# A change to a kernel

A Trainium2 kernel in raw Bass. Each change is traced through the code before it is run; then its result is given, and at the end why.

## The inputs

From the reference program:

~~~python
D_MODEL = 2048
BATCH = 1
SEQ = 256
DEPTH = 2
D_MIX = D_MODEL
HEAD_DIM = 128
N_HEADS_A = 8
N_HEADS_B = 8
D_A = N_HEADS_A * HEAD_DIM
D_B = N_HEADS_B * HEAD_DIM
IDX_HEADS = 16
IDX_DIM = 64
TOPK_MAX = 256
Q_BLOCK = 128
RET_CHUNK = 128
N_BUCKETS = 32
MAX_EXACT = 16
MAX_DISTANCE = 128
ROPE_BASE = 10000.0
EPS = 1e-6
IN_SIZES = (D_A, HEAD_DIM, HEAD_DIM, D_A, IDX_HEADS * IDX_DIM, IDX_DIM, IDX_HEADS, D_B, D_B, D_B, D_B)
N_IN = 2 * D_A + 2 * HEAD_DIM + IDX_HEADS * IDX_DIM + IDX_DIM + IDX_HEADS + 4 * D_B
DEPTH_2 = 1
PLE_DIM = 256
D_CONV = D_MODEL // 2
CONV_K = 3
D_REC = D_MODEL // 2
HG_HEAD_DIM = 128
HG_HEADS = D_REC // HG_HEAD_DIM
HG_VDIM = D_REC // HG_HEADS
CHUNK = 64
LB_FLOOR = 1e-30
IN_SPLITS = [D_CONV, D_CONV, D_CONV, D_CONV,
             D_REC, D_REC, D_REC, D_REC,
             D_MODEL, D_MODEL]
IN_COLS = sum(IN_SPLITS)
_drawn_inputs = setup_inputs
def setup_inputs(seed=0):
    out = dict(first_inputs(seed))
    for name, value in second_inputs(seed + 1).items():
        if name != "x":
            out[name + "_2"] = value
    return out
def setup_inputs(seed=0):
    import zlib
    import numpy as np
    out = dict(_drawn_inputs(seed))
    spreads = {}
    factors = {'q_norm_gain': 8.0,
     'k_norm_gain': 8.0,
     'ret_norm_gain': 4.968,
     'norm_mix_g_2': 4.236,
     'hg_norm_g_2': 64.0,
     'ple_norm_g_2': 64.0,
     'final_norm_g_2': 7.743,
     'p_2': 8.0,
     'w_ple_gate_2': 8.0,
     'w_ple_proj_2': 8.0}
    for name, (base, spread) in spreads.items():
        noise = np.random.default_rng([zlib.crc32(name.encode()), seed]).standard_normal(out[name].shape)
        drawn = base * np.exp(spread * noise) if base else spread * noise
        out[name] = __import__('jax').numpy.asarray(drawn.astype(out[name].dtype))
    for name, factor in factors.items():
        out[name] = (out[name] * factor).astype(out[name].dtype)
    return out
~~~

## The kernel

This version passes the check below. Parts that the changes do not touch are left out, as marked.

~~~python
from contextlib import ExitStack, contextmanager
import math
import numpy as np
import concourse.bass as bass
from concourse import mybir
F32 = mybir.dt.float32
F32R = mybir.dt.float32r
BF16 = mybir.dt.bfloat16
I32 = mybir.dt.int32
U8 = mybir.dt.uint8
ALU = mybir.AluOpType
ACT = mybir.ActivationFunctionType
AX = mybir.AxisListType.X
ds = bass.ds
P = 128
D = 2048
S = 256
M = S // P
KT = D // P
DEPTH = 2
HD = 128
NH = 8
# ... lines 23 to 45 left out
C_ID = 0
C_MASK = C_ID + P
# ... lines 48 to 56 left out
V1 = {"b_mod": (0, 96), "norm_gain": (96, 32)}
# ... lines 58 to 64 left out
KPG = P // NB
# ... lines 66 to 102 left out
class Seen:
    def __init__(self, eng, sem, start=0):
        self.eng, self.sem, self.n, self.i, self.per, self.base = eng, sem, start, None, 0, 0
    def next(self, more=1):
        self.n += more
        return self.n + self.base if self.i is None else self.i * self.per + (self.base + self.n)
    def skip(self, n):
        self.n += n
    def ahead(self, n):
        v = self.next(n)
        self.n -= n
        return v
@contextmanager
def loop(eng, turns, per):
    with eng.Fori(0, turns) as i:
        for s, n in per.items():
            s.i, s.per, s.base, s.n = i, n, s.n, 0
        yield i
        for s, n in per.items():
# ... lines 122 to 125 left out
def build(nc, x, c, positions, rel_bias, norm_gain, w_mod, b_mod, w_in, q_norm_gain, k_norm_gain, ret_norm_gain,
# ... lines 127 to 129 left out
    with ctx:
# ... lines 131 to 144 left out
        vcol = sb("vcol", [P, P + NV2])
        modc = sb("modc", [P, DEPTH * 48])
# ... lines 147 to 156 left out
        ident = kst[:, C_ID:C_ID + P]
        maskt = kst[:, C_MASK:C_MASK + 2 * P]
        eps = kst[:, C_EPS:C_EPS + 1]
        ones = kst[:, C_MASK + P:C_MASK + P + 1]
# ... lines 161 to 184 left out
        def v1(n, i=0, k=1):
            return vcol[:, V1[n][0] + i:V1[n][0] + i + k]
        def v2(n, i=0, k=1):
            return vcol[:, P + V2[n][0] + i:P + V2[n][0] + i + k]
# ... lines 189 to 216 left out
        def level_views(dst, src, levels_of=range(LEVELS)):
            for n in levels_of:
                h = 64 >> n
                dv, sv = (a.rearrange("p (n two t) -> p n two t", two=2, t=h) for a in (dst[:, n, :], src))
                yield (n, (dv[:, :, 0, :], sv[:, :, 0, :]), (dv[:, :, 1, :], sv[:, :, 1, :]),
                       sv[:, :, 0, h - 1:h].broadcast_to([P, S // (2 * h), h]))
        def of_layer(l):
            return lambda k: (one(acol, l * KT + k), one(modc, l * 48 + k))
# ... lines 225 to 229 left out
        tps = ctx.enter_context(nc.psum_tensor("tps", [P, 2, CH], F32))
        sps = ctx.enter_context(nc.psum_tensor("sps", [P, 2, CH], F32))
# ... lines 232 to 258 left out
        mod_summed = sem("mod_summed")
        mod_ready = sem("mod_ready")
        mod_taken = sem("mod_taken")
# ... lines 262 to 363 left out
        p_hi = sem("p_hi")
        p_lo = sem("p_lo")
# ... lines 366 to 394 left out
            return (wb2 if j < 2 else wa2)[:, 4 * (j % 2):4 * (j % 2) + 4, ds(col, n)]
        REC, GATES = 4096, 8192
        W2_PARTS = [(REC, 2), (REC + 1024, 4), (REC + 3072, 2), (GATES, 8)]
        CG, BG, XA, ZA = 0, 1024, 2048, 3072
        CONV_PAIRS = [(CG, BG), (XA, ZA), (CG + CH, XA + CH), (BG + CH, ZA + CH)]
        def slots_of_chunks():
            plan, item, piece = [{}, {}], 0, 8 * 4
            for l in range(DEPTH):
                for k in range(0 if l else FRONT, NCH + 5):
                    rows, mods = [], {}
                    for j in range(4):
                        rows.append(item % RAW)
                        item += 1
                        if 2 * j + 1 in PIECES[l].get(k, ()):
                            mods[2 * j + 1] = piece // 8, piece % 8, item % RAW
                            item, piece = item + 1, piece + 1
                    plan[l][k] = rows, mods
# ... lines 412 to 433 stand in the diff
        @block.sync
        def _(sp):
            free = Seen(sp, raw_read)
            def mod_pair(i, j):
                slot = (10 * i + j) % RAW
                sp.wait_ge(raw_read, free.next(2))
                for b in range(2):
                    sp.dma_start(raw[:, slot, :, :].rearrange("p (k a) n -> p k a n", a=2)[:, :, b, :],
                                 wm[0][:, 2 * j:2 * j + 2, b * D + i * CH:b * D + (i + 1) * CH])\
                      .then_inc(raw_landed[slot], 16)
            def vector_rows(name, ap, done):
                o, k = V2[name]
                sp.dma_start(xn[o:o + k, 0, 0, :], ap.rearrange("l (k p) -> (l k) p", p=P)).then_inc(done, 16)
            sp.dma_start(kst[:, :], consts).then_inc(s_const, 16)
            vector_rows("c", c, s_c)
            for j in range(2):
                mod_pair(0, j)
            sp.dma_start(xres[:, :, :], x_rows).then_inc(s_x, 16)
            sp.dma_start(vcol[0:96, 0:P], b_mod.rearrange("l (k p) -> (l k) p", p=P)).then_inc(s_vec, 16)
            sp.dma_start(vcol[96:128, 0:P], norm_gain.rearrange("l (k p) -> (l k) p", p=P)).then_inc(s_vec, 16)
# ... lines 454 to 461 left out
            def pieces(src, col, n, width=CH, kts=4):
                for j in range(RAW):
                    sp.wait_ge(raw_read, free.next(2))
                    sp.dma_start(raw[:, j, 0:kts, 0:width], src(j, col, width)).then_inc(raw_landed[j], 16)
            def land_pair(slot, src):
                sp.wait_ge(raw_read, free.next(2))
                sp.dma_start(raw[:, slot, :, :].rearrange("p (k a) n -> p k (a n)", a=2), src).then_inc(raw_landed[slot], 16)
            def land(slot, src, width=CH):
                sp.wait_ge(raw_read, free.next(2))
                sp.dma_start(raw[:, slot, :, 0:width], src).then_inc(raw_landed[slot], 16)
# ... lines 472 to 509 left out
        def _(pe):
            pe.sem_inc(split_used, SPL)
            pe.sem_inc(turned, 2)
            pe.sem_inc(mod_summed, 2)
# ... lines 514 to 519 left out
            def layer_pair(p):
# ... lines 521 to 524 left out
                for e in range(2):
                    for m in range(M):
                        o, col = e * S + m * P, (2 * p + e) * P
                        tr = pe.transpose(tps[:, p % 2, o:o + P], xl[:, m, col:col + P], ident)
                    tr.then_inc(turned, 1)
            def layer_ready(x):
                if x < 6:
                    layer_pair(x + 2)
                if x < 8:
                    t_lo.skip(2)
                    pe.wait_ge(turn_lo, t_lo.ahead(2))
            def gemm(turns, halves, group, width=CH, side=None, side_per=None, at=None,
# ... lines 537 to 539 left out
                def last_by_rows(n):
                    buf = (n // group + base) % 2
                    for m in range(M):
                        for x, (slot, kts) in enumerate(halves[n:]):
                            if m == 0:
                                pe.wait_ge(raw_read, lo.next(reads))
                            for u, kt in enumerate(kts):
# ... lines 547 to 550 left out
                                mm = pe.matmul(o, lo_m, w_hi[:, slot, u, 0:width], start=False,
                                               stop=x == 3 and u == len(kts) - 1)
                            if m == 1:
                                mm.then_inc(split_used, 1)
                        if m == 0:
                            mm.then_inc(first_rows, 1)
                def body(t, first):
                    for x, (slot, kts) in enumerate(halves):
# ... lines 559 to 561 left out
                            continue
                        buf = (x // group + base) % 2
                        if ready and first:
                            ready(x)
                        if x % group == 0:
                            pe.wait_ge(acc_taken, taken.next())
                        pe.wait_ge(raw_read, lo.next(reads))
                        for u, kt in enumerate(kts):
                            for m in range(M):
                                hi_m, lo_m = (a[:, kt, m * P:(m + 1) * P] for a in (ht_hi, ht_lo))
                                start, stop = x % group == 0 and u == 0, x % group == group - 1 and u == len(kts) - 1
                                o = acc[:, buf, m, 0:width]
                                pe.matmul(o, hi_m, w_hi[:, slot, u, 0:width], start=start, stop=False)
                                pe.matmul(o, hi_m, w_lo[:, slot, u, 0:width], start=False, stop=False)
                                mm = pe.matmul(o, lo_m, w_hi[:, slot, u, 0:width], start=False, stop=stop)
                        mm.then_inc(split_used, 1)
                        if at:
                            l, k = at[0], at[1] + x // 8
# ... lines 580 to 591 stand in the diff
                if turns == 1:
                    body(0, True)
                elif side:
                    body(0, True)
                    with loop(pe, turns - 1, {**per, **(side_per or {})}) as i:
                        body(i + 1, False)
                else:
                    with loop(pe, turns, per) as i:
                        body(i, False)
            def chunk_halves(n):
                return [(h % SPL, (2 * h, 2 * h + 1)) for h in range(8)] * n
            early = [0]
            def early_pair(p, source, wait):
                if p == 0:
                    early[0] = t_lo.n
                wait(p)
                for e in range(2):
                    pe.wait_ge(turn_lo, t_lo.ahead(0))
                    for m in range(M):
                        o = e * S + m * P
                        tr = pe.transpose(tps[:, p % 2, o:o + P], source(2 * p + e, m), ident)
                tr.then_inc(turned, 2)
                t_lo.skip(2)
            def early_side(at, source, wait):
                def side(t, x, first):
                    if at < x <= at + 6:
                        early_pair(x - at - 1, source, wait)
                return side
            def late_side(source, wait):
                def side(t, x, first):
                    if x == 3 or x == 4:
                        early_pair(x + 3, source, wait)
                return side
            def early_ready(x):
                if x < 8:
                    pe.wait_ge(turn_lo, early[0] + 2 * x + 4)
            def x_columns(k, m):
                return xres[:, m, k * P:(k + 1) * P]
            pe.wait_ge(s_const, 16)
            pe.wait_ge(s_c, 16)
# ... lines 632 to 646 stand in the diff
                w, g0 = (S, 2 * n) if n < 16 else (P, 4 * (n - 16))
                b_t = bucket_b[:, 0:S] if n < 16 else bucket_b[:, S:S + P]
                for e in range(CH // w):
                    at = P * (g0 + e)
                    mm = pe.matmul(key_cols[:, e * w:(e + 1) * w], key_pick[:, at:at + P], b_t, start=True, stop=True)
                mm.then_inc(keys_spread, 1)
            def look_up(n):
                if n % 4 == 0 and n:
                    pe.wait_ge(bias_ready, n // 4)
                pe.wait_ge(onehot_ready, n + 1)
                w = S if n < 16 else P
                for e in range(CH // w):
                    for m in range(w // P):
                        c = (n % 4 * (CH // w) + e) * KPG * NH + m * S
                        mm = pe.matmul(bias_cols[:, c:c + KPG * NH], onehot[:, n % 2, e * w + m * P:e * w + (m + 1) * P],
                                       rb_diag, start=True, stop=True)
                mm.then_inc(onehot_used, 1)
# ... lines 664 to 676 left out
            def pair_sums():
                pe.wait_ge(mod_taken, m_taken.next())
                m_taken.skip(1)
                pe.wait_ge(mod_ready, m_ready.next())
                for b in range(2):
                    for j in range(4):
                        mm = pe.matmul(tps[:, 1, 4 * b + j:4 * b + j + 1], macc[:, b, 0, j * P:(j + 1) * P], ones,
                                       start=True, stop=True)
                mm.then_inc(mod_summed, 2)
            def turn_rows(k):
# ... lines 687 to 689 left out
                for e in range(2):
                    for m in range(M):
                        o = e * S + m * P
                        tr = pe.transpose(tps[:, 0, o:o + P], xs[:, m, (k + e) * P:(k + e + 1) * P], ident)
                tr.then_inc(xt_turned, 1)
            def quarter_half(i, g, h):
                if g == 0:
                    t_lo.skip(2)
                    pe.wait_ge(turn_lo, t_lo.ahead(2))
                pe.wait_ge(raw_read, lo.next())
                slot = 2 * g + h
                for u in range(2):
                    kt = 4 * i + 2 * h + u
                    for m in range(M):
# ... lines 704 to 707 left out
                        mm = pe.matmul(o, lo_m, w_hi[:, slot, u, :], start=False, stop=kt == KT - 1)
                mm.then_inc(split_used, 1)
# ... lines 710 to 713 left out
            pe.transpose(tps[:, 0, 0:P], vcol[:, 0:P], ident)
            pe.transpose(tps[:, 0, P:P + NV2], xn[0:NV2, 0, 0, :], ident[0:NV2, 0:NV2]).then_inc(vec_turned, 1)
# ... lines 716 to 738 left out
            def index_queries(g):
                for b in range(2):
                    for m in range(M):
                        o = QI + (2 * g + b) * P
                        tr = pe.transpose(tps[:, 0, b * S + m * P:b * S + (m + 1) * P], proj[:, m, o:o + P], ident)
                tr.then_inc(qi_turned, 1)
            def index_dots(b):
                for e in range(2):
                    pe.wait_ge(dots_used, dots.next())
                    r = slice(64 * e, 64 * e + 64)
                    pe.matmul(sps[:, e, 0:P], qt[r, b, 0:P], kit[r, 0:P], start=True, stop=True)
                    pe.matmul(sps[:, e, P:P + S], qt[r, b, P:S], kit[r, :], start=True,
                              stop=True).then_inc(dots_ready, 1)
            def index_start(t, x, first):
                if x == 12:
                    pe.wait_ge(acc_taken, taken.ahead(1))
                    pe.wait_ge(k_ready, kr.next())
                    for m in range(M):
                        tr = pe.transpose(tps[:, 0, m * P:(m + 1) * P], xn[:, 0, m, :], ident)
                    tr.then_inc(k_turned, 1)
                if x == 14:
                    pe.wait_ge(kt_ready, ktt.next())
                    index_queries(0)
            def index(t, x, first):
                if x % 2 == 0:
                    k = x // 2
                    if k % 2 == 0:
                        pe.wait_ge(qit_ready, qit.next())
                    index_dots(k % 2)
                    if k % 2 and k < 7:
# ... lines 769 to 774 stand in the diff
                    gate_columns(l)
                if x == 10:
                    if l == 0:
                        pe.wait_ge(gate_rows, gt.next())
                    pe.wait_ge(k_ready, kr.next())
                    for m in range(M):
                        tr = pe.transpose(tps[:, 0, S + m * P:S + (m + 1) * P], xn[:, 1, m, :], ident)
                    tr.then_inc(k_turned, 1)
            def heads(t, x, first):
                if first and x == 0:
                    pe.wait_ge(kt_ready, ktt.next())
                    pe.wait_ge(mod_taken, m_taken.ahead(1))
                if x % 8 == 5:
                    pe.wait_ge(mod_taken, m_taken.ahead(1))
                if t == 2 and x == 3:
                    gate_columns(1)
                if t == 2 and x == 5:
                    pe.wait_ge(gate_rows, gt.next())
                for b in range(2):
                    if x % 8 == 0:
                        pe.wait_ge(qn_ready, qn.next())
                        for m in range(M):
                            tr = pe.transpose(tps[:, b, m * P:(m + 1) * P], xn[:, b, m, :], ident)
                        tr.then_inc(qn_turned, 1)
# ... lines 799 to 804 left out
                    if x % 8 == 5:
                        pe.wait_ge(probs_ready, prb.next())
                        for n in range(3):
                            tr = pe.transpose(tps[:, b, n * P:(n + 1) * P], lg[:, b, n * P:(n + 1) * P], ident)
                        tr.then_inc(probs_turned, 1)
# ... lines 810 to 816 left out
            def retention(l, u):
# ... lines 818 to 828 left out
                if u < 16 and n == 0:
                    pe.wait_ge(mod_taken, m_taken.ahead(1))
                for b in range(2):
                    h = 2 * p + b
                    if u < 16 and n == 0:
                        pe.wait_ge(rot_done, rd.next())
                        for w, col in enumerate((QB, KB)):
                            for m in range(M):
                                tr = pe.transpose(tps[:, b, w * S + m * P:w * S + (m + 1) * P],
                                                  proj[:, m, col + h * HD:col + (h + 1) * HD], ident)
                        tr.then_inc(rqk_turned, 1)
                    if u < 16 and n == 2:
                        if p == 0:
                            pe.wait_ge(y_ready, yr.ahead(2))
# ... lines 843 to 847 left out
            def gated_outputs(l):
                def wait(p):
                    if p == 0:
                        pe.wait_ge(y_ready, yr.ahead(2))
# ... lines 852 to 863 left out
            def embedding_turned(t, x, first):
                if x == 11:
                    pe.wait_ge(p_landed, 16)
                    for k in range(2):
                        for m in range(M):
                            o = k * S + m * P
                            tr = pe.transpose(tps[:, 0, o:o + P], p_in[:, m, k * P:(k + 1) * P], ident)
                    tr.then_inc(p_turned, 1)
            def next_layer(t, x, first):
                if x == 2:
                    pe.wait_ge(mod_taken, m_taken.ahead(1))
                    layer_pair(0)
                    layer_pair(1)
            for l in range(DEPTH):
                if l:
                    pe.wait_ge(mod_taken, m_taken.ahead(1))
# ... lines 880 to 887 left out
                if l == 0:
# ... lines 889 to 891 left out
                    pe.wait_ge(p_lo, 1)
# ... lines 893 to 901 left out
            def hgrn_scores(w):
# ... lines 903 to 918 left out
                for lv in range(3):
                    h = 64 >> lv
                    for m, c0 in enumerate(at):
                        for s0 in range(0, P, 2 * h):
                            for s in range(s0, s0 + h, 32):
                                n, t = min(h, 32), slice(s0 + h, s0 + 2 * h)
                                mm = pe.matmul(region[m][0][s:s + n, t], wk[:, lv, c0 + s:c0 + s + n],
                                               wk[:, lv, c0 + t.start:c0 + t.stop], start=True, stop=True)
                mm.then_inc(hg_a, 1)
# ... lines 928 to 934 left out
            def hgrn(t, x, first):
                g, n, c = 2 * t + x // 8, x % 8, x // 8
                begin = first and x < 8
                if n == 1:
                    pe.wait_ge(hg_in, hin.next())
                    for b in range(2):
                        for m in range(M):
                            tr = pe.transpose(tps[:, 0, b * S + m * P:b * S + (m + 1) * P], xn[:, b, m, :], ident)
                    tr.then_inc(hg_turned, 1)
# ... lines 944 to 954 left out
            def conv_turn(b, u=True, gate=True):
                pe.wait_ge(cv_in, cin.next())
                pe.wait_ge(cv_y, cy.next())
                for m in range(M):
                    if u:
                        tr = pe.transpose(tps[:, b, m * P:(m + 1) * P], xn[:, b, m, :], ident)
                    if gate:
                        tr = pe.transpose(tps[:, b, S + m * P:S + (m + 1) * P], lgc[:, b, m, :], ident)
                tr.then_inc(cv_turned, 1)
# ... lines 964 to 966 left out
            def conv_second(t, x, first):
                if x in (2, 3, 5, 6):
                    conv_turn((2, 3, 5, 6).index(x) % 2, gate=False)
                if 10 <= x < 14:
                    if x == 10:
                        pe.wait_ge(hg_y, 1 + NH)
                    for b in range(2):
                        col = 3072 + (2 * (x - 10) + b) * P
                        pe.wait_ge(cv_y, cy.ahead(1 + b))
                        pe.wait_ge(turn_lo, t_lo.next())
                        for m in range(M):
                            tr = pe.transpose(tps[:, b, m * P:(m + 1) * P], proj[:, m, col:col + P], ident)
                        tr.then_inc(turned, 1)
            def outputs_ready(x):
                if x < 4:
                    pe.wait_ge(turn_lo, t_lo.ahead(2) - 6 + 2 * x)
                else:
                    pe.wait_ge(ya_lo, 2 * x - 6)
            def last_gates(t, x, first):
                if first and (x == 1 or x == 3):
                    pe.wait_ge(turn_lo, t_lo.ahead(2))
                    for b in range(2):
                        conv_turn(b, u=False)
            for col, n in W2_PARTS:
# ... lines 991 to 993 left out
                elif col == REC:
# ... lines 995 to 1014 left out
        def _(act):
# ... lines 1016 to 1029 left out
            def link(ins):
                ins.then_inc(act_link, 1)
                act.wait_ge(act_link, linked.next())
            linked = Seen(act, act_link)
            def split(turns, nh, group, width=CH, halves=2, evac=None, side=None, side_per=None, at=None,
# ... lines 1035 to 1075 left out
                elif flush:
# ... lines 1077 to 1144 left out
            def steps(n, count):
                for j in range(n, n + count):
# ... lines 1147 to 1152 left out
                    act.activation(o, o, ACT.Relu, bias=ones, scale=-1.0).then_inc(onehot_ready, 1)
# ... lines 1154 to 1180 left out
            act.activation(vcol[:, 0:P], tps[:, 0, 0:P], ACT.Copy)
            act.activation(vcol[:, P + KT:P + NV2], tps[:, 0, P + KT:P + NV2], ACT.Copy).then_inc(vec_ready, 1)
# ... lines 1183 to 1215 left out
            def embedding_tiles(t, x, first):
                if x == 15:
                    act.wait_ge(p_turned, 1)
                    act.activation(pt_hi, tps[:, 0, :].rearrange("p (k t) -> p k t", t=S), ACT.Copy).then_inc(p_hi, 1)
# ... lines 1220 to 1251 left out
            for l in range(DEPTH):
# ... lines 1253 to 1282 left out
                def squares(a, z):
                    act.wait_ge(acc_taken, first_acc + (6 if a else 7))
                    for m in range(M):
# ... lines 1286 to 1288 left out
                        link(r)
# ... lines 1290 to 1531 left out
            at = slice(3 * CH, 4 * CH)
# ... lines 1533 to 1546 left out
        def _(dve):
            dve.sem_inc(raw_read, 8)
            dve.sem_inc(mod_taken, 1)
# ... lines 1550 to 1556 left out
            def link(ins):
                ins.then_inc(dve_link, 1)
                dve.wait_ge(dve_link, linked.next())
# ... lines 1560 to 1563 left out
            def split(turns, nh, group, width=CH, halves=2, evac=None, side=None, side_per=None, at=None,
# ... lines 1565 to 1571 left out
                def body(t, first):
                    for x in range(nh):
                        j = x // halves % RAW
                        if at:
                            here = at[0], at[1] + x // 8, x % 8
                            rows, mods = PLAN[here[0]][here[1]]
                            j = rows[x % 8 // 2]
                        pair = turning.get(x) if turning and first else None
                        if pair in (1, 5, 7):
                            layer_scaled(pair, scales)
                        dve.wait_ge(hi_ready, hi.next())
                        dve.tensor_tensor(w_lo[:, x % SPL, :, 0:width],
                                          raw[:, j, 2 * (x % halves):2 * (x % halves) + 2, 0:width],
                                          w_hi[:, x % SPL, :, 0:width].bitcast(F32), ALU.subtract)\
                           .then_inc(raw_read, 2 // halves)
                        own.skip(2 // halves)
                        if pair is not None:
                            if pair == 3:
                                layer_scaled(pair, scales)
                            layer_low(pair)
# ... lines 1592 to 1598 stand in the diff
                        if evac and x % group == min(3, group - 1) and not (first and x < group):
                            g = x // group - 1
                            take(t * gb + g, (g + base) % 2)
                        if first and prior and x == prior_at:
                            last, n, size = prior
                            dve.wait_ge(split_used, results.next(size))
                            last(n, 1 - base)
                        if side:
                            side(t, x, first)
                body(0, True)
                if turns > 1:
                    per = {hi: nh, results: nh if evac else 0, **(side_per or {})}
                    if evac in owners:
                        per.update(owners[evac])
                    per.update({s: 16 * nh // (RAW * halves) for s in m_land})
                    per[own] = nh
                    with loop(dve, turns - 1, per) as i:
                        body(i + 1, False)
                if not evac:
                    results.skip(turns * nh)
                elif flush:
# ... lines 1620 to 1626 left out
            def layer_scaled(p, scales):
                if p % 2:
# ... lines 1629 to 1631 left out
                    for e in range(2):
                        scale, bias = scales(2 * p + e)
                        r = dve.tensor_scalar(h32[:, p % 2, e, :], tps[:, p % 2, e * S:(e + 1) * S], scale, bias,
                                              ALU.mult, ALU.add)
# ... lines 1636 to 1641 left out
            def early_pair(p, gain=None):
                dve.wait_ge(turn_hi, t_hi.next(2))
                for e in range(2):
                    k = 2 * p + e
                    src, h, o = tps[:, p % 2, e * S:(e + 1) * S], ht_hi[:, k, :].bitcast(F32), ht_lo[:, k, :]
                    if gain and gain(k) is not None:
                        r = dve.scalar_tensor_tensor(o, src, gain(k), h, ALU.mult, ALU.subtract)
                    else:
                        r = dve.tensor_tensor(o, src, h, ALU.subtract)
# ... lines 1651 to 1662 left out
            link(dve.tensor_copy(pcol, pcol_i))
            for m in range(M):
                o, q = (slice(0, S), slice(0, S)) if m == 0 else (slice(S, 384), slice(P, S))
# ... lines 1666 to 1669 left out
            def buckets():
                dve.wait_ge(clip_ready, 1)
                dve.wait_ge(sign_used, NB - EXACT - 1)
                dve.scalar_tensor_tensor(bucket_b, sps[:, 1, 0:384], 0.5, bucket, ALU.mult, ALU.add).then_inc(buckets_ready, 1)
# ... lines 1674 to 1677 left out
            dve.wait_ge(vec_ready, 1)
            m_free, m_sum = Seen(dve, mod_summed), Seen(dve, mod_summed, 2)
            m_land = [Seen(dve, s) for s in raw_landed]
            own = Seen(dve, raw_read, 8)
            def mod_piece(n, q, slot):
                to = home(n)
                if q == 0:
                    dve.wait_ge(mod_summed, max(2 + 8, 2 * n))
                dve.wait_ge(raw_landed[slot], m_land[slot].next(16))
                for u in range(2):
                    src, c_col = raw[:, slot, 2 * u:2 * u + 2, :], v2("c", 2 * q + u)
                    if q == 0 and u == 0:
                        r = dve.tensor_scalar(to, src, c_col, None, ALU.mult)
                    else:
                        dve.wait_ge(raw_read, own.ahead(0))
                        r = dve.scalar_tensor_tensor(to, src, c_col, to, ALU.mult, ALU.add)
                    r.then_inc(raw_read, 1)
                    own.skip(1)
# ... lines 1696 to 1705 stand in the diff
                dve.wait_ge(squares_ready, sqr.next(8))
                dve.tensor_reduce(st[:, 0:2], st[:, 56:64].rearrange("p (m g) -> p m g", m=M), AX, ALU.add)\
                   .then_inc(row_summed, 1)
            def row_inverse():
                dve.wait_ge(root_ready, root.next())
                dve.reciprocal(st[:, 22:24], st[:, 2:4]).then_inc(rstd_ready, 1)
            def row_scale():
                row_sum()
                row_inverse()
            def row_steps(x):
                if x == 9:
                    row_sum()
                if x == 10:
                    row_inverse()
            def angles():
                for m in range(M):
                    r = dve.tensor_scalar(ang[:, m, :], kst[:, C_INV:C_INV + HD // 2], pcol[:, m:m + 1], None, ALU.mult)
                link(r)
                big = 1.5 * 2 ** 23
                link(dve.tensor_scalar(ang_n, ang, 1.0 / (2 * math.pi), big, ALU.mult, ALU.add))
                link(dve.tensor_scalar(ang_n, ang_n, -big, None, ALU.add))
# ... lines 1727 to 1730 left out
                for cc in (c1, c2, c3):
                    link(dve.scalar_tensor_tensor(ang, ang_n, -cc, ang, ALU.mult, ALU.add))
                link(dve.tensor_scalar(ang, ang, 3.1415925, -3.1415925, ALU.min, ALU.max))
                link(dve.tensor_scalar(ang_n, ang, -1.0, None, ALU.mult))
                dve.tensor_tensor(ang_n, ang, ang_n, ALU.min).then_inc(rot_ready, 1)
            def lower_bound():
                dve.wait_ge(lb_exp, 1)
                link(dve.reciprocal(lb_t[:, 0, :], lb_t[:, 1, :]))
                link(dve.tensor_tensor(lb_t[:, 0, :], lb_t[:, 0, :], lb_t[:, 1, :], ALU.mult))
                link(dve.tensor_tensor(lb_t[:, 1, :], lb_t[:, 0, :], lb_t[:, 0, :], ALU.subtract))
                link(dve.tensor_scalar(lb_t[:, 1, :], lb_t[:, 1, :], 0.0, 1.0 - 1e-6, ALU.max, ALU.min))
                dve.tensor_scalar(lbc[:, 0:NH], lb_t[:, 1, :], -1.0, 1.0, ALU.mult, ALU.add)
                link(dve.tensor_scalar(lbc[:, NH:2 * NH], lb_t[:, 1, :], 1e-30, None, ALU.max))
            modc_pairs, b_pairs = (a[:, o:o + 2 * KT].rearrange("p (a k) -> p a k", a=2) for a, o in
                                   ((modc, 0), (vcol, V1["b_mod"][0])))
            def columns(i):
                at = slice(4 * i, 4 * i + 4)
                dve.wait_ge(mod_summed, m_sum.next(2))
                dve.tensor_tensor(modc_pairs[:, :, at], tps[:, 1, 0:8].rearrange("p (a k) -> p a k", a=2), b_pairs[:, :, at],
                                  ALU.add).then_inc(mod_taken, 2)
                dve.wait_ge(mod_taken, 1 + 2 * (i + 1))
                dve.scalar_tensor_tensor(acol[:, at], modc[:, KT + 4 * i:KT + 4 * i + 4], 1.0,
                                         v1("norm_gain", 4 * i, 4), ALU.add, ALU.mult).then_inc(columns_ready, 1)
            def modulate(i, j, u):
# ... lines 1755 to 1757 left out
                kt, src, to = 2 * j + u, raw[:, slot, 2 * u:2 * u + 2, :], macc[:, :, u, :]
                if j == 0:
                    r = dve.tensor_scalar(to, src, v2("c", kt), None, ALU.mult)
                else:
                    dve.wait_ge(raw_read, own.ahead(-1))
                    r = dve.scalar_tensor_tensor(to, src, v2("c", kt), to, ALU.mult, ALU.add)
# ... lines 1764 to 1770 left out
            dve.wait_ge(mod_summed, m_free.next(2))
            for u in range(2):
                modulate(0, 0, u)
            for i in range(4):
# ... lines 1775 to 1785 left out
                dve.wait_ge(raw_read, own.ahead(0))
                dve.tensor_tensor(macc[:, :, 0, :], macc[:, :, 0, :], macc[:, :, 1, :], ALU.add).then_inc(mod_ready, 1)
# ... lines 1788 to 1797 left out
                for e in range(2):
                    if i < 3:
                        if e == 0:
                            dve.wait_ge(mod_summed, m_free.next(2))
                        modulate(i + 1, 0, e)
                    tiles_low(4 * i + 2 * e)
            results.skip(16)
            groups[0] += 2
            rl, sc, lbr, prb, ho = (Seen(dve, s) for s in (relu_ready, scores_ready, lb_ready, probs_ready, heads_out))
            du, rsr, rtk, rrt = Seen(dve, dots_used, 1), Seen(dve, rs_ready), Seen(dve, ret_taken, 2), Seen(dve, ret_root)
            gar, mbr = Seen(dve, ga_ready), Seen(dve, idx_causal)
            mbd = Seen(dve, mb_ready)
            mtk = Seen(dve, mod_taken, 1)
            mtk.skip(8)
            def gains_of_layer(l):
                dve.wait_ge(mod_taken, mtk.next(12))
                dve.scalar_tensor_tensor(acol[:, l * KT:(l + 1) * KT], modc[:, l * 48 + KT:l * 48 + 2 * KT], 1.0,
                                         v1("norm_gain", l * KT, KT), ALU.add, ALU.mult).then_inc(scale_ready, 1)
# ... lines 1816 to 1822 stand in the diff
                    dve.wait_ge(rstd_ready, 4)
                dve.tensor_scalar(xl[:, 1, c * CH:(c + 1) * CH], xres[:, 1, c * CH:(c + 1) * CH], st[:, 23:24], None,
                                  ALU.mult).then_inc(rows_scaled[1], 1)
            def layer_rows(t, x, first):
                if first and x < 2:
                    rows_by_scale(2 + x)
            for l in range(DEPTH):
                if l:
                    split(1, 4, 1, halves=1, side=gains_of_second, prior=(last_rows, 3, 8), prior_at=2)
                    row_scale()
                    rows_by_scale(0)
                    rows_by_scale(1)
                def index_sum(k):
                    for e in range(2):
                        dve.wait_ge(relu_ready, rl.next())
                        dve.wait_ge(dots_used, du.next())
                        for m in range(M):
                            o = slice(0, P) if m == 0 else slice(P, 384)
                            w = WI + 2 * k + e
                            r = dve.scalar_tensor_tensor(idx[:, o], sps[:, e, o], proj[:, m, w:w + 1], idx[:, o],
                                                         ALU.mult, ALU.add)
# ... lines 1844 to 1854 left out
                def norms_and_selection(t, x, first):
                    if x == 0 or x == 2:
                        index_sum(6 + x // 2)
                    if x == 2:
                        dve.wait_ge(dots_used, du.ahead(1))
# ... lines 1860 to 1865 left out
                    if 5 <= x < 5 + TOPK // 8:
                        for m in range(M):
                            r = dve.max(tmp8[:, m, :], tiles[m])
                        link(r)
                        for m in range(M):
                            r = dve.match_replace(tiles[m], tmp8[:, m, :], tiles[m], -3.4e38)
                        link(r)
# ... lines 1873 to 1878 left out
                def outputs(col):
                    for b in range(2):
                        dve.wait_ge(probs_ready, prb.next())
                        link(dve.reciprocal(st[:, 52 + 2 * b:54 + 2 * b], st[:, 48 + 2 * b:50 + 2 * b]))
# ... lines 1883 to 1888 left out
                def heads(t, x, first):
                    if x % 8 == 3 and not (first and x < 8):
                        outputs(t * (-4 * HD) + (GA + (4 if x > 8 else 10) * HD))
                    if x % 8 == 6:
                        for b in range(2):
                            dve.wait_ge(scores_ready, sc.next())
                            dve.wait_ge(lb_ready, lbr.next())
                            link(dve.scalar_tensor_tensor(lg[:, b, :], sps[:, b, 0:384], SCALE, lb_s[:, b, :],
                                                          ALU.mult, ALU.add))
                            dve.tensor_reduce(st[:, 44 + 2 * b:45 + 2 * b], lg[:, b, 0:P], AX, ALU.max, negate=True)\
                               .then_inc(logits_ready, 1)
                            dve.tensor_reduce(st[:, 45 + 2 * b:46 + 2 * b], lg[:, b, P:384], AX, ALU.max, negate=True)\
                               .then_inc(max_ready, 1)
                def retention(u):
# ... lines 1903 to 1914 left out
                    if u % 4 == 0 and 8 <= u <= 20:
# ... lines 1916 to 1919 left out
                        link(r)
# ... lines 1921 to 1924 left out
                    if u % 4 == 2 and 10 <= u <= 22:
                        dve.wait_ge(ret_root, rrt.next())
                        link(dve.reciprocal(st[:, 4:8], st[:, 0:4]))
# ... lines 1928 to 1939 left out
                link(dve.memset(idx, 0.0))
# ... lines 1941 to 1948 left out
                def rotate(h):
# ... lines 1950 to 1956 left out
                    link(dve.tensor_tensor(t4[3], x2, cos, ALU.mult))
                    dve.tensor_tensor(x1, t4[0], t4[1], ALU.subtract)
                    dve.tensor_tensor(x2, t4[2], t4[3], ALU.add).then_inc(rot_done, 1)
# ... lines 1960 to 1976 left out
                def gated_rows(g, b, l=l):
# ... lines 1978 to 1980 left out
                    dve.tensor_tensor(t, t, proj[:, 1, g % 2 * 1024:(g % 2 + 1) * 1024].rearrange("p (m n) -> p m n", m=M),
                                      ALU.add).then_inc(x_ready, 1)
                def outputs_turned(t, x, first):
                    early_tiles(x, None, True, of_outputs(l))
                def last_rows(g, b):
                    gated(g, b)
                    at = slice(g * CH, (g + 1) * CH)
                    dve.wait_ge(acc_taken, 2 + LAYER - 4)
                    for m, done in enumerate((x_half, x_ready)):
                        y = proj[:, 1, 1024 + m * CH:1024 + (m + 1) * CH]
                        dve.tensor_tensor(xres[:, m, at], xres[:, m, at], y, ALU.add).then_inc(done, 1)
                def embedding_tiles(t, x, first):
                    if x == 15:
                        dve.wait_ge(p_hi, 1)
                        dve.tensor_tensor(pt_lo, tps[:, 0, :].rearrange("p (k t) -> p k t", t=S), pt_hi.bitcast(F32),
                                          ALU.subtract).then_inc(p_lo, 1)
# ... lines 1997 to 2013 left out
            def hgrn_merge():
                dve.wait_ge(hg_a, har.next())
                for r in range(5):
                    dve.sem_inc(dve_passed, 1)
                    src = (sps[:, r // 2, r % 2 * S:(r % 2 + 1) * S] if r < 4 else tps[:, 1, 0:S])\
                        .rearrange("p (m t) -> p m t", m=M)
                    o = dve.copy_predicated(hat, lvm[:, r, :].unsqueeze(1).broadcast_to([P, M, P]), src)
                    if r < 4:
                        link(o)
# ... lines 2023 to 2038 left out
            def hgrn(t, x, first):
# ... lines 2040 to 2048 left out
                if n == 5:
# ... lines 2050 to 2052 left out
                    link(dve.tensor_scalar(hb, hs[:, 0:S], one_lb, floor, ALU.mult, ALU.add))
                    dve.tensor_scalar(hs[:, 0:S], hb, 2.0 ** -60, None, ALU.max)
                    dve.tensor_scalar(hs[:, S:2 * S], hb, 2.0 ** -60, 2.0 ** 60, ALU.min, ALU.mult).then_inc(hg_f, 1)
                if n == 6:
                    dve.wait_ge(hg_ln, hln.next())
                    link(dve.tensor_tensor(hs[:, 0:S], hs[:, 0:S], hs[:, S:2 * S], ALU.add))
                    for m in range(M):
                        r = dve.tensor_tensor_scan(bsc[:, m, :], ones128, lfs[:, m, :], 0.0, ALU.mult, ALU.add)
# ... lines 2061 to 2076 left out
            for col, n in W2_PARTS:
                accs.skip(n)
                if col == GATES:
                    dve.wait_ge(s_levels, 16)
                    link(dve.memset(hat, 0.0))
# ... lines 2082 to 2088 left out
            def conv_taps(k, gate):
                b = k % 2
                dve.wait_ge(cv_u, cuu.next())
                link(dve.tensor_scalar(ct[:, b, :], ut[:, b, 2:258], one(cw, 16 + k), None, ALU.mult))
                link(dve.scalar_tensor_tensor(ct[:, b, :], ut[:, b, 1:257], one(cw, 8 + k), ct[:, b, :], ALU.mult, ALU.add))
                if gate:
                    link(dve.scalar_tensor_tensor(ct[:, b, :], ut[:, b, 0:256], one(cw, k), ct[:, b, :], ALU.mult, ALU.add))
                    r = dve.tensor_tensor(yp[:, k, :], ct[:, b, :], tps[:, b, S:2 * S], ALU.mult)
                else:
                    r = dve.scalar_tensor_tensor(yp[:, k, :], ut[:, b, 0:256], one(cw, k), ct[:, b, :], ALU.mult, ALU.add)
# ... lines 2099 to 2146 left out
            def add_x(g, b):
                xs = xres[:, :, ds(g * CH, CH)]
                dve.tensor_tensor(xs, acc[:, b, :, :], xs, ALU.add).then_inc(acc_taken, 1)
# ... lines 2150 to 2154 left out
            def weighted(g):
                dve.wait_ge(acc_taken, accs.next())
                e, xs = (a[:, :, g * CH:(g + 1) * CH] for a in (emb_in, xres))
                link(dve.tensor_tensor(e, e, proj[:, :, g * CH:(g + 1) * CH], ALU.mult))
                dve.tensor_tensor(xs, xs, e, ALU.add).then_inc(x_ready, 1)
# ... lines 2160 to 2170 left out
            at = slice(3 * CH, 4 * CH)
            dve.wait_ge(fin_g, 16)
            for m in range(M):
                dve.wait_ge(gate_ready, m + 1)
                link(dve.tensor_tensor(emb_in[:, m, at], emb_in[:, m, at], proj[:, m, at], ALU.mult))
                dve.tensor_tensor(xres[:, m, at], xres[:, m, at], emb_in[:, m, at], ALU.add).then_inc(x_half, 1)
                dve.wait_ge(end_squares, 9 + m)
                dve.tensor_reduce(st[:, m:m + 1], end_sums[:, m, :], AX, ALU.add).then_inc(end_summed, 1)
# ... lines 2179 to 2185 left out
        def _(pool):
            pool.sem_inc(x_ready, 2)
            pool.wait_ge(s_const, 16)
            pool.tensor_copy(key_pick.rearrange("p (k b) -> p k b", b=NB), bc(ident, NB)).then_inc(pick_ready, 1)
            linked = Seen(pool, pool_link)
            def link(ins):
                ins.then_inc(pool_link, 1)
                pool.wait_ge(pool_link, linked.next())
# ... lines 2194 to 2212 left out
            for l in range(DEPTH):
# ... lines 2214 to 2217 left out
                pool.wait_ge(turned, xfree.ahead(2))
# ... lines 2219 to 2234 left out
                if l == 0:
                    pool.wait_ge(mod_taken, 1 + 12)
                    pool.wait_ge(bias_ready, 6)
                with loop(pool, 2, {qnf: 4, lbf: 4}) as i:
                    for n in range(4):
# ... lines 2240 to 2244 left out
                        pool.tensor_tensor(lb_s[:, b, :], bias[:, ds(h, 1), :].rearrange("p a k -> p (a k)"), mb,
                                           ALU.add).then_inc(lb_ready, 1)
# ... lines 2247 to 2261 left out
            def hgrn_scale():
                pool.wait_ge(hg_ss, hss.next(2))
                link(pool.tensor_tensor(st[:, 2:4], st[:, 0:2], eps.broadcast_to([P, M]), ALU.add))
# ... lines 2265 to 2287 left out
            def conv_inputs(k, u=True, gate=True):
                b, at = k % 2, slice(k * P, (k + 1) * P)
# ... lines 2290 to 2306 left out
            def mix(col):
                return lambda o, k: pool.tensor_tensor(o, proj[:, :, ds(4096 + col + k * P, P)],
                                                       proj[:, :, ds(6144 + col + k * P, P)], ALU.add)
# ... lines 2310 to 2316 left out
            for g in range(3):
                pool.wait_ge(x_ready, 2 + 8 + g + 1)
                at = slice(g * CH, (g + 1) * CH)
# ... lines 2320 to 2325 left out
_INS = ["x", "c", "positions", "rel_bias", "norm_gain", "w_mod", "b_mod", "w_in", "q_norm_gain", "k_norm_gain",
# ... lines 2327 to 2341 left out
~~~

## The check

Each version is built for the chip and then run in the instruction-level simulator with its race detector on. The run must end, and the outputs must be finite and agree with the reference within bounds. A version can fail by a data race, a semaphore race, a deadlock, NaN or inf, wrong values, a read of memory that it has not written, or a refusal by the build. The simulator fills memory that was never written with NaN and refuses most reads of bytes that still belong to an earlier tile.

## Change 1, to the kernel above

~~~diff
--- before.py
+++ after.py
@@ -412,22 +412,21 @@
                 assert item % RAW == 0 and piece % 8 == 0
             return plan
         PLAN = slots_of_chunks()
-        SUM_AT, TAKE_AT = {}, {}
+        SUMS, TAKES = {}, {}
         for l in range(DEPTH):
             for k in range(0 if l else FRONT, NCH + 5):
                 for x, (n, q, slot) in PLAN[l][k][1].items():
                     if q == 7:
-                        SUM_AT[n], TAKE_AT[n] = (l, k, 7), (l, k + 1, 3)
                         if 8 <= k < 11:
                             at = k if x == 1 else k + 1
-                            SUM_AT[n], TAKE_AT[n] = (l, at, 1), (l, at, 5)
-                        if k == 11:
-                            SUM_AT[n], TAKE_AT[n] = (l, k + 1, 2), (l, k + 1, 6)
-                        if k == 13:
-                            SUM_AT[n], TAKE_AT[n] = (l, k + 2, 7), (l, k + 3, 3)
-                        if k == 18:
-                            SUM_AT[n], TAKE_AT[n] = (l, k, 5), None
-        SUMS, TAKES = ({v: n for n, v in d.items() if v} for d in (SUM_AT, TAKE_AT))
+                            SUMS[l, at, 1], TAKES[l, at, 5] = (n, (0, 1)), (n, (0, 1))
+                        elif k == 11 or k == 12:
+                            SUMS[l, 12, 2], TAKES[l, 12, 6] = (n, (0, 1)), (n, (0, 1))
+                        elif k == 18:
+                            SUMS[l, k, 6] = n, (0, 1)
+                        else:
+                            SUMS[l, k, 7], TAKES[l, k + 1, 3] = (n, (0,)), (n, (0,))
+                            SUMS[l, k + 1, 2], TAKES[l, k + 1, 6] = (n, (1,)), (n, (1,))
         def home(n):
             return (macc_h if n in (6, 7, 11) else macc)[:, n % 2, :, :]
         block = ctx.enter_context(nc.Block())
@@ -580,12 +579,14 @@
                             if x % 8 in PLAN[l][k][1]:
                                 lo.skip(2)
                             if (l, k, x % 8) in SUMS:
-                                n = SUMS[l, k, x % 8]
+                                n, parts = SUMS[l, k, x % 8]
                                 if 8 <= k < 12:
                                     pe.wait_ge(qt_ready, qtr.ahead(2))
                                 if k == 12:
                                     pe.wait_ge(rqt_ready, rq.ahead(2))
-                                mod_sums(home(n))
+                                if k == 18:
+                                    pe.wait_ge(p_hi, 1)
+                                mod_columns(home(n), parts)
                         if side:
                             side(t, x, first)
                 per = {taken: len(halves) // group, lo: len(halves)}
@@ -632,15 +633,16 @@
             pe.transpose(tps[:, 0, P:P + KT], xn[0:KT, 0, 0, :], ident[0:KT, 0:KT]).then_inc(vec_turned, 1)
             m_taken = Seen(pe, mod_taken)
             m_ready = Seen(pe, mod_ready)
-            def mod_sums(src):
+            def mod_columns(src, parts):
                 pe.wait_ge(mod_taken, m_taken.next())
-                m_taken.skip(1)
-                pe.wait_ge(mod_ready, m_ready.next())
-                for e in range(2):
+                m_taken.skip(len(parts) - 1)
+                if 0 in parts:
+                    pe.wait_ge(mod_ready, m_ready.next())
+                for e in parts:
+                    b = e if len(parts) == 2 else 1
                     for j in range(4):
-                        mm = pe.matmul(tps[:, 1, 4 * e + j:4 * e + j + 1], src[:, e, j * P:(j + 1) * P], ones,
-                                       start=True, stop=True)
-                mm.then_inc(mod_summed, 2)
+                        tr = pe.transpose(tps[:, b, j * P:(j + 1) * P], src[:, e, j * P:(j + 1) * P], ident)
+                tr.then_inc(mod_summed, len(parts))
             def spread_keys(n):
                 if n >= 1:
                     pe.wait_ge(spread_read, n)
@@ -769,6 +771,7 @@
                         index_queries(k // 2 + 1)
             def gate_columns(l):
                 pe.wait_ge(mod_taken, 1 + 12 * (l + 1))
+                pe.wait_ge(mod_taken, m_taken.ahead(1))
                 pe.transpose(tps[0:KT, 0, 0:P], modc[:, l * 48 + 32:l * 48 + 48], ident).then_inc(gate_turned, 1)
             def gate_and_keys(l, x):
                 if x == 9 and l == 0:
@@ -1592,7 +1595,7 @@
                         if x % halves == 0:
                             m_land[j].skip(16)
                         if at and here in TAKES:
-                            mod_take(TAKES[here])
+                            mod_take(*TAKES[here])
                         if at and x % 8 in mods:
                             n, q, slot = mods[x % 8]
                             mod_piece(n, q, slot)
@@ -1696,10 +1699,13 @@
                 if q == 7:
                     dve.wait_ge(raw_read, own.ahead(0))
                     dve.sem_inc(mod_ready, 1)
-            def mod_take(n):
-                dve.wait_ge(mod_summed, m_sum.next(2))
-                dve.tensor_tensor(modc[:, 8 * n:8 * n + 8], tps[:, 1, 0:8], vcol[:, V1["b_mod"][0] + 8 * n:V1["b_mod"][0] + 8 * n + 8],
-                                  ALU.add).then_inc(mod_taken, 2)
+            def mod_take(n, parts):
+                dve.wait_ge(mod_summed, m_sum.next(len(parts)))
+                at = slice(8 * n + 4 * parts[0], 8 * n + 4 * (parts[-1] + 1))
+                src = tps[:, :, :] if len(parts) == 2 else tps[:, 1:2, :]
+                link(dve.tensor_reduce(modc[:, at], src.rearrange("p b (j q) -> p (b j) q", q=P), AX, ALU.add))
+                dve.tensor_tensor(modc[:, at], modc[:, at], v1("b_mod", at.start, at.stop - at.start), ALU.add)\
+                   .then_inc(mod_taken, len(parts))
             root, accs = Seen(dve, root_ready), Seen(dve, acc_taken, 2)
             sqr = Seen(dve, squares_ready)
             def row_sum():
@@ -1816,7 +1822,7 @@
                 dve.wait_ge(scale_ready, l)
             def gains_of_second(t, x, first):
                 if x == 1:
-                    mod_take(9)
+                    mod_take(9, (0, 1))
                     gains_of_layer(1)
             def rows_by_scale(c):
                 if c == 0:
~~~

### Trace

1. The hunks in order.
- `SUMS`/`TAKES` now map (l, k, x) to `(n, parts)`. For 8 ≤ k < 11, and for k = 11 or 12, both parts go together. k = 18 sums at x = 6 with both parts. Otherwise part 0 is summed at (k, 7) and taken at (k+1, 3), and part 1 at (k+1, 2) and (k+1, 6).
- The gemm body unpacks `n, parts`, adds `pe.wait_ge(p_hi, 1)` for k = 18, and calls `mod_columns`.
- `mod_sums` (matmul with ones, 8 columns of tps bank 1) becomes `mod_columns`: 128×128 transposes filling tps bank 1, or banks 0 and 1.
- `gate_columns` gains a wait on `mod_taken`.
- The split calls `mod_take(*...)`.
- `mod_take` reduces tps along the free axis into modc, links, then adds b_mod.
- `gains_of_second` takes `(9, (0, 1))`.

2. Values. The old matmul gave, for column q of block j, the sum of `src[:, e, j*P+q]` over partitions. A transpose puts column q on partition q with the 128 old partitions along the free axis, and `tensor_reduce` over q in `"p b (j q) -> p (b j) q"` adds them. The order (b, j) gives modc columns 8n+4e+j. For one part, `tps[:, 1:2, :]` gives four columns at 8n+4·part. `v1("b_mod", at.start, ...)` starts at column 0+at.start, as before. The values agree.

3. Legality. Each transpose is fp32 [128,128] into one bank, and 4×128 columns are exactly 512 fp32. The reduce has one PSUM input and spans two banks; the Trainium skill says one instruction may read several PSUM banks on trn2. The following add reads SBUF only. modc is written and then read on the same engine, and `link` puts a completion wait between the two.

4. Counts. `mod_taken` starts at 1 and `m_taken` at 0. A pair waits for n+1 and skips one more, while a single waits for n+1 and skips 0. Takes add `len(parts)`, so each n still moves it by 2. `mod_summed` starts at 2 and also moves by 2 per n. The buffer guard `max(2 + 8, 2 * n)` asks for 2+2(n−1) from n = 5 on, meaning all parts of 0..n−2, and at n = 4 for 10, all four front sums, so `home(n)` is free before it is rewritten, split or not. For part 1 alone `mod_ready` is not awaited again; part 0's wait already covered that buffer.

5. Does the split pair hang? PE at (k+1, 2) waits for the take that DVE makes at (k+1, 3). PE has already issued the x = 2 matmuls and the `split_used` increment on them. DVE's x = 3 needs the x = 3 high half, whose slot was freed by an earlier half. The evacuation at x = 3 comes after TAKES and needs the previous chunk's matmuls. No cycle appears in the printed lines. Which k end an n is set by `PIECES`, which is left out, so key collisions cannot be formed here.

6. Bank 0 in chunks 8 to 11. `heads` transposes q into both banks at x % 8 == 0, and the sum at x = 1 waits `qt_ready, qtr.ahead(2)`, both heads' copies. The probabilities at x % 8 == 5 wait `m_taken.ahead(1)` before writing tps, so the reduce has finished. Chunk 12 waits `rq.ahead(2)` likewise.

7. `gate_columns` writes bank 0. Its new wait, `m_taken.ahead(1)`, asks that every sum issued so far has been taken, which is the wait the wider use of bank 0 needs. For l = 1 the existing value 25 already equals all twelve takes.

8. Chunk 18. The sum used to touch only tps[:, 1, 0:8]; with parts (0, 1) it overwrites tps[:, 0, 0:512] too. Who else holds bank 0 there? `embedding_turned` at x == 11 transposes p_in into all of tps[:, 0]. Two engines read it. ACT at x == 15: `act.activation(pt_hi, tps[:, 0, :]...).then_inc(p_hi, 1)`. DVE at x == 15: `dve.wait_ge(p_hi, 1)`, then the subtract of `tps[:, 0, :]` and pt_hi into pt_lo, `.then_inc(p_lo, 1)`.

9. The new wait is on `p_hi`, the event that starts the DVE read; the end of that read is `p_lo`. So PE and DVE are released together by one increment. PE's first transpose writes tps[:, 0, 0:128] while DVE streams tps[:, 0, :].

10. Could another wait order DVE's read ahead of the transposes? `mod_taken` (the previous take) and `mod_ready` (the last piece of n = 9) come from DVE no later than chunk 18's pieces. `raw_read` at PE's own half covers DVE up to that half's subtraction. If the embedding gemm starts at k = 17, x == 11 is (18, 3), x == 15 is (18, 7) and the sum is at x = 14; DVE's subtract at x = 15 is then later than everything PE awaited. If it started a chunk earlier, `raw_read` for later halves would cover the read, but then the p_hi wait would be idle. The call's starting chunk is left out. The printed `pe.wait_ge(p_lo, 1)` under `if l == 0` comes later than this sum, so it does not order DVE's read ahead of these transposes.

11. Does the wait hang instead? ACT at x = 15 needs `p_turned`, issued at PE's x = 11, and a slot freed by an earlier half. It arrives.

12. `gains_of_second` takes both banks at x == 1 of the next layer, and `next_layer` waits `m_taken.ahead(1)` before `layer_pair(0)`. This holds.

13. Weighing: arithmetic, counts and the other bank 0 uses hold. The chunk 18 transposes into tps bank 0 are ordered after ACT's read but not after DVE's read of the same bank, which p_hi itself releases. A write against a read on one bank is expected to be reported as a data race (and could spoil pt_lo). The remaining doubt is the unseen start of that gemm and the unseen `PIECES`.

Verdict before the run: it fails with a data race (chance of passing: 17 in 100).

### Result

The version failed with a data race.

~~~text
PsumBankConflict: PSUM bank conflict (core 0): PE WRITE(tps) and the earlier DVE READ(tps) both use PSUM bank 4, partitions 0-31, and nothing orders them: the earlier instruction is DVE instruction #629 and engine PE is only synchronized with DVE instructions through #627.
Prior Instruction I-13971 : DVE TensorTensor wait:S[p_hi]>=1 out=[dt.float32r@ht_lo_set+1024:[[4096, 128], [1, 512]]] in=[dt.float32@tps_set:[[1024, 128], [1, 512]], dt.float32@ht_hi_set+1024:[[4096, 128], [1, 512]]] op=AluOpType.subtract  update:S[p_lo]++1
Current Instruction I-3744 :  PE Matmult wait:S[mod_ready]>=10 out=[dt.float32@tps_set:[[1024, 128], [1, 128]]] in=[dt.float32@kst_set:[[500, 128], [1, 128]], dt.float32@scr_set+4096:[[6144, 128], [1, 128]]] start_tensor_calc=True stop_tensor_calc=True is_transpose=True tile_size=(128, 128) tile_position=(0, 0) 
~~~

## Trying a fix

Steps 8 to 10 found it. DVE #629 is the subtract that waits `p_hi` and raises `p_lo`; the transpose is I-3744 (`mod_ready>=10`, n = 9), writing `tps` bank 0, PSUM bank 4. PE knows DVE only through #627. The chunk 18 wait must name `p_lo`.

~~~diff
--- before.py
+++ after.py
@@ -586,5 +586,5 @@
                                     pe.wait_ge(rqt_ready, rq.ahead(2))
                                 if k == 18:
-                                    pe.wait_ge(p_hi, 1)
+                                    pe.wait_ge(p_lo, 1)
                                 mod_columns(home(n), parts)
                         if side:
~~~

`p_lo` comes when DVE's subtract completes, and that subtract waits for ACT's `p_hi`, so both reads of bank 0 precede the transposes. The new risk is a deadlock: DVE must reach x == 15 while PE stands at x == 14. It needs only ACT's half 15, which the `p_hi` wait already required, and landed pieces. A later bank conflict hidden by this one remains possible, since some users of `tps` are left out. Chance of passing: 85 in 100.

The patched version passed the check.

The run confirms that DVE's subtract comes before the chunk 18 transposes and that no deadlock follows; the patched version was not run on a chip. It cures the fault and gives up only the overlap of these two. The forecast's "needs only ACT's half 15" rests in part on left-out lines, those of ACT's `split` and of `PIECES`. A `mod_piece` with q == 0 also waits on `mod_summed`, but after n = 9 that piece can only be of n = 10, whose guard of 20 is met by the sums through n = 8, before PE stands at x == 14.

## Why change 1 failed

A TensorE write to PSUM must be ordered after the completion of every earlier read of its bank and quadrant by another engine, and the increment that releases such a read cannot supply that. The Trainium skill's PSUM page gives the rule per bank and quadrant: a TensorE write meeting a VectorE read there raises `PSUM_COLLISION` and spoils the read, so on a chip the run would go wrong whenever the two overlap (not run). Before the change the sum stayed in `tps[:, 1, 0:8]`, outside the embedding's bank.

The trace in hindsight. The verdict was right, and by the right cause; steps 8 and 9 decided it. The counts recheck: takes of 2 per n give 25 after twelve, and `mod_ready` reaches 10 at n = 9, four from the front plus one each for n = 4 to 9.

Step 10 rested on the unprinted starting chunk of the embedding gemm. The message settles that doubt: no wait of PE, `raw_read` included, covered the subtract. Step 5's doubt about `PIECES` and colliding keys did not surface, and the patched version passes with the same tables. Step 11's question of a hang is settled too, since the patched version waits even later, on `p_lo`, and ends.

To carry over. When a PSUM write is widened into a bank that another phase uses, list every other engine that uses the bank in the quadrants written, and wait on the completion of each of its earlier accesses, or of one that is itself ordered after the others; the increment that starts one of those readers does not order the write after it.
